# A change to a kernel

A Trainium2 kernel in Tile. Each change is traced through the code before it is run; then its result is given, and at the end why.

## The inputs

From the reference program:

~~~python
D_MODEL = 1024
BATCH = 1
SEQ = 256
DEPTH = 1
N_MEM = 256
HEAD_DIM = 64
N_GMLP_GROUPS = 6
N_FOX_HEADS = 6
N_MEM_HEADS = 4
D_GMLP = N_GMLP_GROUPS * HEAD_DIM
D_FOX = N_FOX_HEADS * HEAD_DIM
D_MEMQ = N_MEM_HEADS * HEAD_DIM
D_MIX = D_GMLP + D_FOX + D_MEMQ
D_IN = 2 * D_GMLP + 3 * D_FOX + N_FOX_HEADS + D_MEMQ
CHUNK = 128
Q_BLOCK = 128
D_FF = 4 * D_MODEL
RMS_EPS = 1e-6
NEG_INF = -1e30
DEPTH_2 = 2
N_MIXERS = 2
A_HEADS = 16
A_KV_HEADS = 2
A_HEAD_DIM = 64
WINDOW = 128
BLOCK = 128
NUM_BUCKETS = 32
MAX_DISTANCE = 128
B_HEADS = 16
Q_LORA = 256
KV_LORA = 128
QK_NOPE = 64
QK_ROPE = 32
V_DIM = 64
ROPE_BASE = 10000.0
D_FF_2 = 2816
EPS = 1e-6
NEG = -1e30
N_A_LAYERS = (DEPTH_2 + 1) // 2
N_B_LAYERS = DEPTH_2 // 2
A_IN_COLS = (A_HEADS + 2 * A_KV_HEADS) * A_HEAD_DIM
B_IN_COLS = Q_LORA + KV_LORA + QK_ROPE
_drawn_inputs = setup_inputs
def setup_inputs(seed=0):
    out = dict(first_inputs(seed))
    for name, value in second_inputs(seed + 1).items():
        if name != "x":
            out[name + "_2"] = value
    return out
def setup_inputs(seed=0):
    import zlib
    import numpy as np
    out = dict(_drawn_inputs(seed))
    spreads = {}
    factors = {'norm_mem': 8.0,
     'gmlp_v_norm': 3.056,
     'ffn_norm1_2': 3.314,
     'mix_norm_2': 3.024,
     'ffn_norm2_2': 3.421,
     'a_q_gain_2': 8.0,
     'a_k_gain_2': 8.0,
     'a_sinks_2': 4.31,
     'b_q_norm_2': 8.0,
     'b_kv_norm_2': 5.047,
     'b_q_gain_2': 8.0,
     'b_k_gain_2': 8.0}
    for name, (base, spread) in spreads.items():
        noise = np.random.default_rng([zlib.crc32(name.encode()), seed]).standard_normal(out[name].shape)
        drawn = base * np.exp(spread * noise) if base else spread * noise
        out[name] = __import__('jax').numpy.asarray(drawn.astype(out[name].dtype))
    for name, factor in factors.items():
        out[name] = (out[name] * factor).astype(out[name].dtype)
    return out
~~~

## The kernel

This version passes the check below. Parts that the changes do not touch are left out, as marked.

~~~python
from contextlib import ExitStack
import numpy as np
import concourse.bass as bass
import concourse.tile as tile
from concourse import mybir
from concourse._compat import with_exitstack
F32 = mybir.dt.float32
F32R = mybir.dt.float32r
BF16 = mybir.dt.bfloat16
I32 = mybir.dt.int32
AF = mybir.ActivationFunctionType
ALU = mybir.AluOpType
AX = mybir.AxisListType
P = 128
T = 256
D = 1024
KT = 8
EPS = 1e-6
NEG = -1e30
CHUNK_COLS = 2048
PART = 1024
STAGGER = 8
DN_CUT = 6
GAINS = ["norm_pre_mix", "norm_post_mix", "norm_pre_ffn", "norm_post_ffn", "norm_mem"]
GAINS2 = ["ffn_norm1_2", "mix_norm_2", "ffn_norm2_2"]
C_GV = 88
C_AQ, C_AK = 91, 92
C_BQN, C_BKVN = 93, 95
C_BQ, C_BK = 96, 97
C_THR = 98
C_BLK = 99
N_COLS = 101
# ... lines 33 to 38 stand in the diff
CW3 = float(np.float32(TWO_PI - CW1 - CW2))
MAGIC = 12582912.0
PI_LO = 3.1415925
@with_exitstack
def block_kernel(ctx: ExitStack, tc: tile.TileContext, a: dict, out: bass.AP, upto: int = 99):
    nc = tc.nc
    pool = lambda name, bufs, **kw: ctx.enter_context(tc.tile_pool(name=name, bufs=bufs, **kw))
    lead = pool("lead", 1)
    wp = pool("wp", 1)
    res = pool("res", 1)
    tp = pool("tp", 2)
    cst = pool("cst", 1)
    sm = pool("sm", 1)
    psp = pool("psp", 8, space=bass.MemoryType.PSUM)
    act, dve, gp, pe = nc.scalar, nc.vector, nc.gpsimd, nc.tensor
    def bank():
        return psp.tile([P, 512], F32, tag="ps", name="ps")
    order = []
    RAW, HL, AHEAD = 3, 6, 4
    class Stream:
        def __init__(self):
            self.nd = self.ns = self.ng = 0
            self.parts, self.hl, self.late = [], {}, None
        def total(self):
            return sum(len(c) for _, c in order)
        def dma(self):
            if self.nd >= len(order):
                return
            ap, cuts = order[self.nd]
            t = wp.tile([P, CHUNK_COLS], F32, tag="raw", bufs=RAW, name=f"raw{self.nd}")
# ... lines 69 to 72 left out
        def split(self, eng=dve):
            i = self.ns
            while len(self.parts) <= i and self.nd < len(order):
                self.dma()
            if i >= len(self.parts):
                return False
            t, n, last = self.parts[i]
            h = wp.tile([P, PART + STAGGER], F32R, tag=f"wh{i % HL}", name=f"wh{i}")
            lo = wp.tile([P, PART + STAGGER], F32R, tag=f"wl{i % HL}", name=f"wl{i}")
            act.copy(h[:, :n], t)
            self.hl[i] = (h, lo)
            self.ns += 1
            self.low(eng)
            self.late = (lo[:, :n], t, h[:, :n], last)
            return True
        def low(self, eng=dve):
            if self.late:
                lo, t, h, last = self.late
                eng.tensor_tensor(out=lo, in0=t, in1=h.bitcast(F32), op=ALU.subtract)
                if last:
                    self.dma()
            self.late = None
        def get(self, ahead=None):
            i = self.ng
            while self.ns < i + 1 + (AHEAD if ahead is None else ahead) and self.split():
                pass
            if self.ns <= i + 2 or self.ns == self.total():
# ... lines 100 to 108 stand in the diff
        for j, k in enumerate(kts):
            c = off + k * n
            s0, s1 = first and j == 0, last and j == len(kts) - 1
            pe.matmul(ps, lhsT=h[:, c:c + m], rhs=x[0][k], start=s0, stop=False)
            pe.matmul(ps, lhsT=h[:, c:c + m], rhs=x[1][k], start=False, stop=False)
            pe.matmul(ps, lhsT=lo[:, c:c + m], rhs=x[0][k], start=False, stop=s1)
    def mm_n(ps, w, off, n, x, tt, kts, first, last):
        h, lo = w
        ts = slice(tt * P, tt * P + P)
        for j, (k, kk) in enumerate(kts):
            c = off + kk * n
            s0, s1 = first and j == 0, last and j == len(kts) - 1
# ... lines 121 to 126 stand in the diff
    xl = [res.tile([P, T], F32R, name=f"xl{k}") for k in range(KT)]
    X = (xh, xl)
    lead.tile([P, 32], F32, name="fill")
    mhalf = lead.tile([P, 32], F32, name="mhalf")
    rbd = lead.tile([P, 3, 64], BF16, name="rbd")
    relb = lead.tile([P, 2, 16], F32, name="relb")
# ... lines 133 to 138 left out
    cols = cst.tile([P, N_COLS], F32, name="cols")
    rows = cst.tile([P, N_ROWS], F32, name="rows")
    posn = cst.tile([P, 2], I32, name="posn")
    gp.memset(mhalf, -0.5)
    ident = kon[:, K_ID:K_ID + P]
# ... lines 144 to 146 left out
    def gcol(i, k):
        return cols[:, i * KT + k:i * KT + k + 1]
    def g2(name, layer):
        return len(GAINS) + 2 * GAINS2.index(name) + layer
    def rstd_pow(dst, src, n):
        gp.tensor_tensor(out=dst, in0=src, in1=mhalf[:, :n], op=ALU.pow)
    def new_acc(tag="acc"):
        return tp.tile([P, T], F32, tag=tag, bufs=2 if tag == "acc" else 1, name=tag)
    def add_sq(acc, k, src):
        if k == 0:
            act.activation(out=acc, in_=src, func=AF.Square)
        else:
            sq = tp.tile([P, T], F32, tag="sq", name="sq")
            act.activation(out=sq, in_=src, func=AF.Square)
            gp.tensor_tensor(out=acc, in0=acc, in1=sq, op=ALU.add)
    def add_sq_gp(acc, k, src):
        sq = acc if k == 0 else tp.tile([P, T], F32, tag="sq", name="sq")
        gp.tensor_tensor(out=sq, in0=src, in1=src, op=ALU.mult)
# ... lines 165 to 169 left out
    def split_plain(h, lo, src):
        act.copy(h, src)
        dve.tensor_tensor(out=lo, in0=src, in1=h.bitcast(F32), op=ALU.subtract)
    def colsum(*accs):
        ps = bank()
        for tt in range(2):
            for i, acc in enumerate(accs):
                pe.matmul(ps[:, tt:tt + 1], lhsT=acc[:, tt * P:tt * P + P], rhs=ones[:, 0:1],
                          start=i == 0, stop=i == len(accs) - 1)
        return ps
    def norm_cols(*accs):
        ps = colsum(*accs)
        ms = sm.tile([P, 2], F32, tag="ms", bufs=3, name="ms")
        dve.tensor_scalar(out=ms, in0=ps[:, 0:2], scalar1=1.0 / D, scalar2=EPS, op0=ALU.mult, op1=ALU.add)
        rs = sm.tile([P, 2], F32, tag="rs", bufs=3, name="rs")
        rstd_pow(rs, ms, 2)
        return ms, rs
    def diag(col2):
        dg = tp.tile([P, T], F32, tag="dg", bufs=1, name="dg")
        for tt in range(2):
            dve.tensor_scalar(out=dg[:, tt * P:tt * P + P], in0=ident, scalar1=col2[:, tt:tt + 1], scalar2=None, op0=ALU.mult)
        return dg
    def bcast_ps(dg):
        ps = bank()
        pe.matmul(ps[:, :T], lhsT=ones, rhs=dg, start=True, stop=True)
        return ps
    def bcast(col2, tag="rb", dg=None):
        ps = bcast_ps(dg if dg is not None else diag(col2))
        rb = tp.tile([P, T], F32, tag=tag, bufs=1, name=tag)
        act.copy(rb, ps[:, :T])
        return rb
    late = []
    def prep(k, g, acc):
        act.activation(out=xh[k], in_=x[k], func=AF.Copy, scale=gcol(g, k))
        if acc is not None:
            add_sq(acc, k, x[k])
        prep_end()
        late.append((k, gcol(g, k)))
    def prep_end():
        while late:
            k, g = late.pop()
            dve.scalar_tensor_tensor(out=xl[k], in0=x[k], scalar=g, in1=xh[k].bitcast(F32), op0=ALU.mult, op1=ALU.subtract)
    def attn_exp(u):
        w0, w1 = u["w"]
        den = sm.tile([P, 2], F32, tag="den", bufs=3, name="den")
        pr = u["pp"].tile([P, w0 + w1], F32, tag="p", name="p")
        nm, scale = u["nm"], u.get("scale")
        for i, sl in enumerate((slice(0, w0), slice(w0, w0 + w1))):
            kw = {} if scale is None else {"scale": scale[i]}
            act.activation(out=pr[:, sl], in_=u["s"][:, sl], func=AF.Exp, bias=nm[:, i:i + 1],
                           accum_out=den[:, i:i + 1], **kw)
# ... lines 221 to 238 left out
        ps = bank()
# ... lines 240 to 251 left out
        st = u["pp"].tile([P, w0 + w1], F32, tag="pt", bufs=2, name="pt")
# ... lines 253 to 260 left out
        ps = opair[0]
# ... lines 262 to 272 left out
    class Pipe:
        def __init__(self, pp, oh, ol):
            self.units, self.n, self.pp, self.oh, self.ol = [], 0, pp, oh, ol
        def add(self, u):
            u["i"] = len(self.units)
            u["pp"] = self.pp
            self.units.append(u)
# ... lines 280 to 285 left out
        def step(self):
            i = self.n
            new, tail, tr, val = self.at(i), self.at(i - 1), self.at(i - 2), self.at(i - 3)
            self.score(i)
            self.score(i + 1)
            if tr:
                attn_t(tr)
            front = new["front"](new, new["ps"]) if new else []
            back = attn_tail(tail) if tail else []
            for op in front[:2] + back[:1] + front[2:4] + back[1:2] + front[4:] + back[2:]:
                op()
            if 1 in opair:
                opair.pop(1)()
            if new:
                attn_exp(new)
            if val:
                attn_o(val, self.oh, self.ol)
            ws.low()
            self.n += 1
            if self.done() and 1 in opair:
                opair.pop(1)()
        def done(self):
            return self.n >= len(self.units) + 3
# ... lines 309 to 315 stand in the diff
            al = [fa.tile([P, T], F32R, name=f"al{j}") for j in range(22)]
            def evac(j, g, u, rb):
                t = tp.tile([P, T], F32, tag="t", name="t")
                dve.tensor_tensor(out=t, in0=g, in1=rb, op=ALU.mult)
                s = ft.tile([P, T], F32, tag="s", name="s")
                act.activation(out=s, in_=t, func=AF.Silu)
# ... lines 322 to 343 stand in the diff
                mm_t(p[:, T:], ws.get(), 0, P, X, range(KT), True, True)
                evac(j, p[:, :T], p[:, T:], rb)
                if extra:
                    extra.pop(0)()
            nacc = new_acc()
            for d in range(KT):
                p = bank()
                for k0, n in ((0, DN_CUT), (DN_CUT, 11 - DN_CUT), (11, DN_CUT), (11 + DN_CUT, 11 - DN_CUT)):
                    mm_t(p[:, :T], ws.get(), 0, P, (ah[k0:], al[k0:]), range(n), k0 == 0, k0 == 11 + DN_CUT)
                t = tp.tile([P, T], F32, tag="t", name="t")
                dve.scalar_tensor_tensor(out=t, in0=p[:, :T], scalar=0.5, in1=rb, op0=ALU.mult, op1=ALU.mult)
                dve.tensor_tensor(out=x[d], in0=x[d], in1=t, op=ALU.add)
                if gnext is None:
                    nc.sync.dma_start(out=out[:, d, :], in_=x[d])
                else:
                    prep(d, gnext, nacc)
                    prep_end()
            return nacc
    def out_proj_start(pipe, oh, ol, sets):
        ps, w, todo = [bank() for _ in range(4)], [], []
        seen = 0
        for ks in sets:
            for d in range(4):
                if not seen:
                    w.append(ws.get(max(0, HL - 2 - d)))
                mm_t(ps[d][:, :T], w[d], 0, P, (oh, ol), ks, not seen, False)
                pipe.done() or pipe.step()
            seen = 1
        while not pipe.done():
            pipe.step()
        return ps, w
    def out_proj(pipe, oh, ol, sets, evac):
        ps, w = out_proj_start(pipe, oh, ol, sets[:-1])
        warm_table(AF.Silu)
        for d in range(KT):
            if d < 4:
                p = ps[d]
                mm_t(p[:, :T], w[d], 0, P, (oh, ol), sets[-1], False, True)
                ws.split()
            else:
                p = bank()
                mm_t(p[:, :T], ws.get(), 0, P, (oh, ol), sum(sets, []), True, True)
            if d == KT - 1:
                ws.low()
            evac(d, p[:, :T])
    def out_proj_add(pipe, oh, ol, sets, gnext):
        nacc = new_acc()
        def evac(d, p):
            dve.tensor_tensor(out=x[d], in0=x[d], in1=p, op=ALU.add)
            prep(d, gnext, nacc)
            if d == KT - 1:
# ... lines 395 to 409 stand in the diff
        dve.tensor_tensor(out=dr, in0=relb[:, 0], in1=relb[:, 1], op=ALU.subtract)
        for part in range(3):
            rt = sm.tile([P, 16], BF16, tag="rt", bufs=2, name="rt")
            dve.tensor_copy(rt, dr)
            for b in range(4):
                dve.tensor_copy(rbd[32 * b:32 * b + 32, part, 16 * b:16 * b + 16], rt[32 * b:32 * b + 32])
            if part < 2:
                dve.tensor_tensor(out=dr, in0=dr, in1=rt, op=ALU.subtract)
    def t5_mask(i, ns, o1):
        qt, sb = (0, i) if i < 4 else (1, i - 4)
        m = 8 // len(ns)
        for j, n in enumerate(ns):
            g = 8 * sb + m * j
            gp.tensor_tensor(out=n, in0=posr[:, None, qt * P:qt * P + P].to_broadcast([P, m, P]),
                             in1=posc[:, g:g + m, None].to_broadcast([P, m, P]), op=ALU.subtract)
            dve.tensor_scalar(out=o1[j], in0=n, scalar1=cols[:, C_THR:C_THR + 1], scalar2=None, op0=ALU.is_ge)
    def t5_mm(o1):
        m = 8 // len(o1)
        ps = bank()
        for g in range(8):
            for part in range(3):
                pe.matmul(ps[:, 64 * g:64 * g + 64], lhsT=o1[g // m][:, g % m, :], rhs=rbd[:, part, :],
                          start=part == 0, stop=part == 2)
        return ps
    def t5_evac(i, ps):
# ... lines 435 to 461 stand in the diff
            src = [a[nm][i, 0], a[nm][i, 1]] if len(a[nm].shape) == 4 else [a[nm][i]]
            for ap in src:
                n = ap.shape[-1]
                cut = cuts.get(nm) or ([DN_CUT * P, n] if nm.startswith("dn") else list(range(PART, n + 1, PART)))
                order.append((ap, cut))
    warm_table(AF.Exp)
    hot = tp.tile([P, 512], BF16, tag="t", name="hot")
    gp.memset(hot, 0.0)
    ph = bank()
    for i in range(N_HOT):
        pe.matmul(ph, lhsT=hot[:, :P], rhs=hot, start=True, stop=True)
    nc.sync.dma_start(out=cols, in_=a["cols"])
    ws.dma()
    for k in range(4):
        nc.sync.dma_start(out=x[k], in_=a["x"][:, k, :])
    ws.dma()
    for k in range(4, KT):
        nc.sync.dma_start(out=x[k], in_=a["x"][:, k, :])
    ws.dma()
# ... lines 481 to 485 left out
    with ExitStack() as es:
        mp = es.enter_context(tc.tile_pool(name="mix", bufs=1))
        pp = es.enter_context(tc.tile_pool(name="mixp", bufs=3))
# ... lines 489 to 492 left out
        uT = [mp.tile([P, T], F32, name=f"uT{i}") for i in range(3)]
        gv = [mp.tile([P, 384], F32, name=f"gv{i}") for i in range(2)]
        fv = [mp.tile([P, 384], F32, name=f"fv{i}") for i in range(2)]
        vm = [mp.tile([P, T], F32, name=f"vm{i}") for i in range(2)]
        oh = [mp.tile([P, T], F32R, name=f"oh{k}") for k in range(KT)]
        ol = [mp.tile([P, T], F32R, name=f"ol{k}") for k in range(KT)]
        wst = mp.tile([P, 6, P], F32, name="wst")
# ... lines 500 to 506 stand in the diff
        def tile_x(dst, ahead=None):
            mm_t(dst, ws.get(ahead), 0, P, X, range(KT), True, True)
        acc = new_acc()
        pf = [bank(), bank()]
        w = ws.get(0)
        for k in range(KT):
            split_to(xh[k], xl[k], x[k], gcol(0, k))
            add_sq_gp(acc, k, x[k])
            if k in (3, 7):
                ws.split()
            if k in (3, 7):
                ws.low()
        for c in range(4):
            for tt in range(2):
                mm_n(pf[tt][:, :390], w, 0, 390, X, tt, [(2 * c, 0), (2 * c + 1, 1)], c == 0, c == 3)
            w = ws.get(min(4, c + 2))
# ... lines 523 to 525 left out
        pq = [bank() for _ in range(3)]
        mm_t(pq[0][:, :T], w, 0, P, X, range(KT), True, True)
        ms_x, rs_x = norm_cols(acc)
        tile_x(pq[0][:, T:])
        dg = diag(rs_x)
        z = sm.tile([P, 2, 6], F32, tag="z", name="z")
        for tt in range(2):
# ... lines 533 to 543 left out
        for tt in range(2):
# ... lines 545 to 548 left out
        macc = new_acc("macc")
# ... lines 550 to 554 left out
        rb = bcast(rs_x, dg=dg)
# ... lines 556 to 605 left out
        pipe = Pipe(pp, oh, ol)
# ... lines 607 to 614 left out
        for i in range(2):
# ... lines 616 to 620 left out
            else:
                _, rs_m = norm_cols(macc)
# ... lines 623 to 637 left out
        for tt in range(2):
# ... lines 639 to 641 left out
        n5 = mp.tile([P, 2, 8, P], I32, tag="ml", name="n5")
        o5 = mp.tile([P, 4, 8, P], BF16, tag="mem", name="o5")
# ... lines 644 to 649 left out
        warm_table(AF.Gelu_apprx_tanh)
        gp.tensor_tensor(out=wst, in0=wst, in1=uone[:, None, :P].to_broadcast([P, 6, P]), op=ALU.mult)
        vs = sm.tile([P, 2, 6], F32, tag="vs", name="vs")
        pu = [bank(), bank()]
        for i in range(3):
            src = pu[i // 2][:, (i % 2) * T:(i % 2) * T + T]
            tile_x(src)
            if i == 0:
                vsq = []
                for tt in range(2):
                    act.activation(out=gv[tt], in_=pg[tt][:, :384], func=AF.Gelu_apprx_tanh, scale=rs_x[:, tt:tt + 1])
                    vsq.append(pp.tile([P, 512], F32, tag="s", bufs=2, name="vsq")[:, :384])
                    act.activation(out=vsq[tt], in_=gv[tt], func=AF.Square)
            pipe.step()
            if i == 0:
                for tt in range(2):
                    dve.tensor_reduce(out=vs[:, tt], in_=vsq[tt].rearrange("p (g d) -> p g d", g=6), axis=AX.X, op=ALU.add)
                dve.tensor_scalar(out=vs, in0=vs, scalar1=1.0 / 64, scalar2=EPS, op0=ALU.mult, op1=ALU.add)
                vr = sm.tile([P, 2, 6], F32, tag="vr", name="vr")
                rstd_pow(vr.rearrange("p a b -> p (a b)"), vs.rearrange("p a b -> p (a b)"), 12)
                for tt in range(2):
                    g3 = gv[tt].rearrange("p (g d) -> p g d", g=6)
                    gp.tensor_tensor(out=g3, in0=g3, in1=vr[:, tt, :, None].to_broadcast([P, 6, 64]), op=ALU.mult)
        for i in range(3):
            src = pu[i // 2][:, (i % 2) * T:(i % 2) * T + T]
# ... lines 675 to 706 stand in the diff
    if upto == 1:
        return dump()
    with ExitStack() as es:
        fa = es.enter_context(tc.tile_pool(name="f1a", bufs=1))
        ft = es.enter_context(tc.tile_pool(name="f1t", bufs=1))
        ah = [fa.tile([P, 2, T], F32R, name=f"ah{j}") for j in range(16)]
        al = [fa.tile([P, 2, T], F32R, name=f"al{j}") for j in range(16)]
        def ev_ff(j, p):
            t = ft.tile([P, 2 * T], F32, tag="t", name="t")
            act.activation(out=t, in_=p, func=AF.Relu)
# ... lines 717 to 738 stand in the diff
            ev_ff(j, p)
            if j == 11:
                _, rs_f = norm_cols(acc)
                r2 = sm.tile([P, 2], F32, tag="r2", name="r2")
                dve.tensor_tensor(out=r2, in0=rs_f, in1=rs_f, op=ALU.mult)
# ... lines 744 to 776 stand in the diff
        bias_b.append(es.enter_context(tc.tile_pool(name="biasb", bufs=1)).tile([P, 16, T], F32, name="biasb"))
        with tc.tile_pool(name="t5", bufs=1) as tp5:
            t5 = list(enumerate(t5, 4))
# ... lines 780 to 786 stand in the diff
                    if 8 <= j < 12:
                        n = tp5.tile([P, 8, P], I32, tag="n", name="n5")
# ... lines 789 to 805 stand in the diff
        pp = es.enter_context(tc.tile_pool(name="swap", bufs=3))
        qT = [mp.tile([P, T], F32, tag="qT", bufs=4, name=f"aq{i}") for i in range(KT)]
        kn = [mp.tile([P, 2, 2, 64], F32, name=f"akn{i}") for i in range(2)]
        kT = [mp.tile([P, T], F32, name=f"akT{i}") for i in range(2)]
        va = [mp.tile([P, P], F32, name=f"av{i}") for i in range(2)]
        oh = [mp.tile([P, T], F32R, name=f"oh{k}") for k in range(KT)]
        ol = [mp.tile([P, T], F32R, name=f"ol{k}") for k in range(KT)]
        rq = mp.tile([P, KT, 2, 2], F32, name="rq")
        ga = mp.tile([P, 32], F32, name="ga")[:, 0:1]
        dve.scalar_tensor_tensor(out=ga, in0=cols[:, C_AQ:C_AQ + 1], scalar=0.125, in1=cols[:, C_AK:C_AK + 1],
                                 op0=ALU.mult, op1=ALU.mult)
        warm_table(AF.Exp)
        w, w2 = ws.get(), ws.get()
        pk = [bank(), bank()]
        for tt in range(2):
            mm_n(pk[tt][:, :T], w, 0, T, X, tt, [(j, j) for j in range(4)], True, False)
            mm_n(pk[tt][:, :T], w2, 0, T, X, tt, [(4 + j, j) for j in range(4)], False, True)
        ms_x, rs_x = norm_cols(acc)
        ex = sm.tile([P, 2], F32, tag="ex", name="ex")
        dve.tensor_scalar(out=ex, in0=ms_x, scalar1=EPS, scalar2=None, op0=ALU.mult)
        ks = sm.tile([P, 2, 2], F32, tag="ks", name="ks")
        for tt in range(2):
            sq = tp.tile([P, T], F32, tag="sq", name="sq")
            act.activation(out=sq[:, :P], in_=pk[tt][:, :P], func=AF.Square)
            dve.tensor_reduce(out=ks[:, tt], in_=sq[:, :P].rearrange("p (h d) -> p h d", h=2), axis=AX.X, op=ALU.add)
# ... lines 831 to 835 left out
        for tt in range(2):
# ... lines 837 to 853 left out
        pipe = Pipe(pp, oh, ol)
# ... lines 855 to 881 left out
            qsq[i] = tp.tile([P, T], F32, tag="sq", name="sq")
# ... lines 883 to 891 left out
        acc = out_proj_add(pipe, oh, ol, [[0, 1, 2, 3], [4, 5], [6, 7]], g2("ffn_norm2_2", 0))
# ... lines 893 to 895 left out
    acc = ffn2(acc, g2("ffn_norm1_2", 1))
# ... lines 897 to 902 left out
        for tt in range(2):
# ... lines 904 to 925 left out
    acc = ffn2(acc, g2("mix_norm_2", 1), [lambda: None] * 5 + [rope_tables])
    if upto == 6:
        return dump()
    with ExitStack() as es:
        mp = es.enter_context(tc.tile_pool(name="mla", bufs=1))
        pp = es.enter_context(tc.tile_pool(name="mlap", bufs=3))
# ... lines 932 to 939 left out
        oh = [mp.tile([P, T], F32R, name=f"oh{k}") for k in range(KT)]
        ol = [mp.tile([P, T], F32R, name=f"ol{k}") for k in range(KT)]
# ... lines 942 to 946 left out
        w, w2 = ws.get(), ws.get()
# ... lines 948 to 953 left out
        sqv = tp.tile([P, T], F32, tag="sq", name="sq")
# ... lines 955 to 959 left out
        w, wk, w2 = ws.get(), ws.get(), ws.get()
# ... lines 961 to 968 left out
        for tt in range(2):
# ... lines 970 to 972 left out
        for tt in range(2):
# ... lines 974 to 985 left out
        csq = tp.tile([P, T], F32, tag="sq", name="sq")
# ... lines 987 to 1011 left out
            s1 = sm.tile([P, 2, 8], F32, tag="s1", bufs=2, name="s1")
# ... lines 1013 to 1041 left out
        def q_rope(b, eng=dve):
# ... lines 1043 to 1065 left out
        pipe = Pipe(pp, oh, ol)
        def head(h, eng=dve):
# ... lines 1068 to 1076 left out
            pipe.add(dict(q=qt_, k=kt_, v=[vb[0][:, 64 * h:64 * h + 64], vb[1][:, 64 * h:64 * h + 64]],
                          w=(P, T), front=front_mla, o=h,
                          scale=[rqb[:, h // 4, 0, h % 4:h % 4 + 1], rqb[:, h // 4, 1, h % 4:h % 4 + 1]]))
# ... lines 1080 to 1155 left out
        acc = out_proj_add(pipe, oh, ol, [[0, 1, 2, 3], [4, 5], [6, 7]], g2("ffn_norm2_2", 1))
# ... lines 1157 to 1159 left out
def _kp(w):
    w = np.asarray(w)
    k, f = w.shape
    return w.reshape(k // P, P, f).transpose(1, 0, 2)
def _tiles(w, per):
    v = _kp(w)
    _, kt, f = v.shape
    n = f // P
    v = v.reshape(P, kt, n, P).transpose(2, 0, 1, 3).reshape(n // per, per, P, kt * P)
    return np.ascontiguousarray(v.transpose(0, 2, 1, 3).reshape(n // per, P, per * kt * P))
def _down(w):
    v = _kp(w)
    _, kt, f = v.shape
    v = v.reshape(P, 2, kt // 2, f // P, P).transpose(3, 1, 0, 2, 4)
    return np.ascontiguousarray(v.reshape(f // P, 2, P, kt // 2 * P))
def _nat(w, parts):
    v = _kp(w)
    _, kt, f = v.shape
    v = v.reshape(P, parts, kt // parts, f).transpose(1, 0, 2, 3)
    return np.ascontiguousarray(v.reshape(parts, P, kt // parts * f))
def _gate_up(g, u):
    g, u = _tiles(g, 1), _tiles(u, 1)
    return np.ascontiguousarray(np.concatenate([g, u], axis=2))
def pack(i):
# ... lines 1184 to 1186 left out
    fm = lambda t: np.ascontiguousarray(t.reshape(T, KT, P).transpose(2, 1, 0))
    o["x"] = fm(i["x"][0])
    o["mem"] = fm(i["mem"][0])
    win, wkv = i["w_in"][0], i["w_mem_kv"][0]
    o["w1q"] = _tiles(win[:, 768:1536], 1)
    o["w1f"] = _nat(win[:, 1536:1926], 4)
    o["w1k"] = _tiles(np.concatenate([win[:, 1926:2182], wkv[:, :256]], axis=1), 2)
# ... lines 1194 to 1202 stand in the diff
            o[f"gu{n}"] = _gate_up(i[f"ffn{f}_wg_2"][layer], i[f"ffn{f}_wu_2"][layer])
            o[f"dn{n}"] = _down(i[f"ffn{f}_wd_2"][layer])
            n += 1
    aw = i["a_w_in_2"][0]
    o["aq"] = _tiles(aw[:, :1024], 2)
    o["akv"] = _nat(aw[:, 1024:], 1)
    o["a_out"] = _tiles(i["a_w_out_2"][0], 2)
    bw = i["b_w_in_2"][0]
    o["bin1"] = np.ascontiguousarray(np.concatenate([_tiles(bw[:, 256:384], 1), _nat(bw[:, 384:416], 1)], axis=2))
    uq = i["b_w_uq_2"][0]
    q = [_nat(np.ascontiguousarray(uq[:, 384 * j:384 * j + 384]), 1) for j in range(4)]
    kv = i["b_w_ukv_2"][0].reshape(128, 16, 2, 64)
    kn, vn = np.ascontiguousarray(kv[:, :, 0]).reshape(1, 128, 1024), np.ascontiguousarray(kv[:, :, 1]).reshape(1, 128, 1024)
    bq = _tiles(bw[:, :256], 1)
    o["bmix"] = np.concatenate([bq[:1], kn], axis=2)
    o["bq1"] = bq[1:]
    o["uqv0"] = np.concatenate([vn[:, :, :512], q[0], q[1]], axis=2)
    o["uqv1"] = np.concatenate([q[2], vn[:, :, 512:], q[3]], axis=2)
    o["b_out"] = _tiles(i["b_w_out_2"][0], 2)
    c = np.zeros((P, N_COLS), f32)
    gains = [i[g][0] for g in GAINS] + [i[g][layer] for g in GAINS2 for layer in range(2)]
    for j, g in enumerate(gains):
        c[:, 8 * j:8 * j + 8] = g.reshape(KT, P).T
    c[:, C_GV:C_GV + 3] = i["gmlp_v_norm"][0].reshape(3, P).T
# ... lines 1227 to 1260 left out
    rb = i["rel_bias_2"]
# ... lines 1262 to 1279 left out
~~~

## The check

Each version is built for the chip and then run in the instruction-level simulator with its race detector on. The run must end, and the outputs must be finite and agree with the reference within bounds. A version can fail by a data race, a semaphore race, a deadlock, NaN or inf, wrong values, a read of memory that it has not written, or a refusal by the build. The simulator fills memory that was never written with NaN and refuses most reads of bytes that still belong to an earlier tile. Tile gives a tile its slot at its first write; tiles of one tag take their slots in the order in which the code first writes them, while other ready work may be reordered; a deadlock over slots is found when the kernel is built.

## Change 1, to the kernel above

~~~diff
--- before.py
+++ after.py
@@ -33,6 +33,7 @@
 R_FORGET, R_SINK, R_QG, R_KG, R_FREQ, N_ROWS = 0, 6, 22, 54, 86, 102
 K_ID, K_U = 0, 128
 N_HOT = 10
+MIX_ORDER = [3, 4, 5, 6, 7, 0, 1, 2]
 TWO_PI = float(2 * np.pi)
 CW1 = 6.28125
 CW2 = float(np.float32(np.round((TWO_PI - CW1) * 2**21) / 2**21))
@@ -100,9 +101,6 @@
                 self.low()
             self.ng += 1
             return self.hl.pop(i)
-        def fill(self):
-            while self.ns < self.ng + HL and self.split(gp):
-                pass
     ws = Stream()
     def mm_t(ps, w, off, n, x, kts, first, last, m=P):
         h, lo = w
@@ -121,6 +119,18 @@
             pe.matmul(ps, lhsT=x[0][k][:, ts], rhs=h[:, c:c + n], start=s0, stop=False)
             pe.matmul(ps, lhsT=x[1][k][:, ts], rhs=h[:, c:c + n], start=False, stop=False)
             pe.matmul(ps, lhsT=x[0][k][:, ts], rhs=lo[:, c:c + n], start=False, stop=s1)
+    def mm_y(banks, w, n, x, kts, first, last):
+        for tt in range(2):
+            for j in range(len(banks[tt])):
+                h, lo = w
+                ts = slice(tt * P, tt * P + P)
+                for i, k in enumerate(kts):
+                    c = (i * len(banks[tt]) + j) * n
+                    s0, s1 = first and i == 0, last and i == len(kts) - 1
+                    ps = banks[tt][j][:, :n]
+                    pe.matmul(ps, lhsT=x[0][k][:, ts], rhs=h[:, c:c + n], start=s0, stop=False)
+                    pe.matmul(ps, lhsT=x[1][k][:, ts], rhs=h[:, c:c + n], start=False, stop=False)
+                    pe.matmul(ps, lhsT=x[0][k][:, ts], rhs=lo[:, c:c + n], start=False, stop=s1)
     ctx.enter_context(tc.manual_schedule())
     x = [res.tile([P, T], F32, name=f"x{k}") for k in range(KT)]
     xh = [res.tile([P, T], F32R, name=f"xh{k}") for k in range(KT)]
@@ -309,7 +319,7 @@
     def warm_table(func):
         t = sm.tile([P, 1], F32, tag="warm", name="warm")
         act.activation(out=t, in_=mhalf[:, 0:1], func=func)
-    def ffn2(acc, gnext, extra=(), start=None, more=()):
+    def ffn2(acc, gnext, extra=(), begun=None):
         extra = list(extra)
         with tc.tile_pool(name="ffa", bufs=1) as fa, tc.tile_pool(name="fft", bufs=2) as ft:
             ah = [fa.tile([P, T], F32R, name=f"ah{j}") for j in range(22)]
@@ -322,22 +332,25 @@
                 f = tp.tile([P, T], F32, tag="f", name="f")
                 dve.tensor_tensor(out=f, in0=u, in1=s, op=ALU.mult)
                 split_plain(ah[j], al[j], f)
-            w, w2 = ws.get(), ws.get()
-            p0, p1 = bank(), bank()
-            lo7, hi = range(KT - 1), [KT - 1]
-            mm_t(p0[:, :T], w, 0, P, X, lo7, True, False)
-            mm_t(p1[:, :T], w2, 0, P, X, lo7, True, False)
-            if start:
-                start()
-            mm_t(p0[:, :T], w, 0, P, X, hi, False, True)
-            mm_t(p1[:, :T], w2, 0, P, X, hi, False, True)
-            p2 = bank()
-            mm_t(p2[:, :T], ws.get(), 0, P, X, range(KT), True, True)
-            ms, rs = norm_cols(acc, *more)
-            mm_t(p2[:, T:], ws.get(), 0, P, X, range(KT), True, True)
-            rb = bcast(rs)
-            evac(0, p0[:, :T], p1[:, :T], rb)
-            evac(1, p2[:, :T], p2[:, T:], rb)
+            if begun:
+                rb = bcast(norm_cols(acc)[1])
+                for j, p in enumerate(begun):
+                    evac(j, p[:, :T], p[:, T:], rb)
+            else:
+                w, w2 = ws.get(), ws.get()
+                p0, p1 = bank(), bank()
+                lo7, hi = range(KT - 1), [KT - 1]
+                mm_t(p0[:, :T], w, 0, P, X, lo7, True, False)
+                mm_t(p1[:, :T], w2, 0, P, X, lo7, True, False)
+                mm_t(p0[:, :T], w, 0, P, X, hi, False, True)
+                mm_t(p1[:, :T], w2, 0, P, X, hi, False, True)
+                p2 = bank()
+                mm_t(p2[:, :T], ws.get(), 0, P, X, range(KT), True, True)
+                ms, rs = norm_cols(acc)
+                mm_t(p2[:, T:], ws.get(), 0, P, X, range(KT), True, True)
+                rb = bcast(rs)
+                evac(0, p0[:, :T], p1[:, :T], rb)
+                evac(1, p2[:, :T], p2[:, T:], rb)
             for j in range(2, 22):
                 p = bank()
                 mm_t(p[:, :T], ws.get(), 0, P, X, range(KT), True, True)
@@ -395,15 +408,38 @@
                 prep_end()
         out_proj(pipe, oh, ol, sets, evac)
         return nacc
-    def y_evac(d, p, y, yacc, gi):
-        if d == KT - 1:
-            sq = tp.tile([P, T], F32, tag="sq", name="sq")
-            act.activation(out=sq, in_=p, func=AF.Square)
-        else:
-            sq = None
-            add_sq(yacc, d, p)
-        act.activation(out=y[d], in_=p, func=AF.Copy, scale=gcol(gi, d))
-        return sq
+    def y_copy(ps, y, ss, tt, h, junk):
+        act.activation(out=junk, in_=ps, func=AF.Square, accum_out=ss[:, h, tt:tt + 1])
+        dve.tensor_copy(y[tt][:, 512 * h:512 * h + 512], ps)
+    def post_scale(rs, r2=None):
+        dg = tp.tile([P, T], F32, tag="dg", bufs=1, name="dg")
+        for tt in range(2):
+            kw = dict(scalar2=None, op0=ALU.mult) if r2 is None else dict(scalar2=r2[:, tt:tt + 1], op0=ALU.mult, op1=ALU.mult)
+            dve.tensor_scalar(out=dg[:, tt * P:tt * P + P], in0=ident, scalar1=rs[:, tt:tt + 1], **kw)
+        return dg
+    class PostAdd:
+        def __init__(self, y, dg, gi, gnext, acc):
+            self.y, self.dg, self.gi, self.gnext, self.acc, self.n = y, dg, gi, gnext, acc, 0
+        def turn(self):
+            d = self.n
+            if d >= KT:
+                return
+            self.n += 1
+            ps = bank()
+            for tt in range(2):
+                pe.matmul(ps[:, tt * P:tt * P + P], lhsT=self.y[tt][:, d * P:d * P + P], rhs=self.dg[:, tt * P:tt * P + P],
+                          start=True, stop=True)
+            dve.scalar_tensor_tensor(out=x[d], in0=ps[:, :T], scalar=gcol(self.gi, d), in1=x[d], op0=ALU.mult, op1=ALU.add)
+            prep(d, self.gnext, self.acc)
+            if d == KT - 1:
+                prep_end()
+        def products(self, outs, w):
+            self.turn()
+            self.turn()
+            for k in range(KT):
+                self.turn()
+                for p, wi in zip(outs, w):
+                    mm_t(p, wi, 0, P, X, [k], k == 0, k == KT - 1)
     def rel_parts():
         gp.memset(rbd, 0.0)
         dr = sm.tile([P, 16], F32, tag="dr", name="dr")
@@ -435,27 +471,12 @@
         dst, o = (bias_a, 32 * i) if i < 4 else (bias_b[0], 32 * (i - 4))
         dve.tensor_tensor(out=dst[:, :, o:o + 32], in0=ps.rearrange("p (s h) -> p h s", h=16),
                           in1=smask[:, None, 32 * i:32 * i + 32].to_broadcast([P, 16, 32]), op=ALU.add)
-    def post_add(y, rb, gnext):
-        def add(d):
-            dve.tensor_tensor(out=y[d], in0=y[d], in1=rb, op=ALU.mult)
-            eng = dve if d < 2 else gp
-            eng.tensor_tensor(out=x[d], in0=x[d], in1=y[d], op=ALU.add)
-            act.activation(out=xh[d], in_=x[d], func=AF.Copy, scale=gcol(gnext, d))
-            late.append((d, gcol(gnext, d)))
-        for d in range(KT):
-            add(d)
-            if d > 1:
-                k, g = late.pop(0)
-                dve.scalar_tensor_tensor(out=xl[k], in0=x[k], scalar=g, in1=xh[k].bitcast(F32), op0=ALU.mult, op1=ALU.subtract)
-        late.reverse()
-        prep_end()
-        return new_acc()
     seq = [("w1f", 0, 4), ("w1q", 0, 6), ("w1k", 0, 2), ("w1m", 0, 1), ("w1v", 0, 2), ("w1u", 0, 3),
-           ("w_out1", 0, 4), ("ff1", 0, 16), ("ff2", 0, 8), ("gu0", 0, 22), ("dn0", 0, 8),
+           ("w_out1", 0, 4), ("ff1", 0, 16), ("ff2", 0, 16), ("gu0", 0, 22), ("dn0", 0, 8),
            ("akv", 0, 1), ("aq", 0, 4), ("a_out", 0, 4), ("gu1", 0, 22), ("dn1", 0, 8),
            ("gu2", 0, 22), ("dn2", 0, 8), ("bin1", 0, 1), ("bmix", 0, 1), ("bq1", 0, 1), ("uqv0", 0, 1), ("uqv1", 0, 1),
            ("b_out", 0, 4), ("gu3", 0, 22), ("dn3", 0, 8)]
-    cuts = {"w1f": [780], "w1v": [768, 1536], "ff2": [1024, 2048], "bin1": [1024, 1280], "uqv0": [512, 1280, 2048],
+    cuts = {"w1f": [780], "w1v": [768, 1536], "bin1": [1024, 1280], "uqv0": [512, 1280, 2048],
             "uqv1": [768, 1280, 2048]}
     for nm, i0, i1 in seq:
         for i in range(i0, i1):
@@ -500,7 +521,8 @@
         bsb = mp.tile([P, 3, P], F32, name="bsb")
         mem_ = mp.tile([P, KT, T], F32, tag="mem", name="mem")
         mem = [mem_[:, k] for k in range(KT)]
-        mh = [mp.tile([P, T], F32R, tag=f"mh{k}", name=f"mh{k}") for k in range(KT)]
+        mh_ = mp.tile([P, KT, T], F32R, tag="mh", name="mh")
+        mh = [mh_[:, k] for k in range(KT)]
         ml_ = mp.tile([P, KT, T], F32R, tag="ml", name="ml")
         ml = [ml_[:, k] for k in range(KT)]
         M = (mh, ml)
@@ -675,32 +697,49 @@
             t = pp.tile([P, 512], F32, tag="s", bufs=2, name="ut")[:, :T]
             dve.tensor_tensor(out=t, in0=src, in1=rb, op=ALU.mult)
             act.activation(out=uT[i], in_=t, func=AF.Gelu_apprx_tanh)
-        for j in range(3):
-            pm = bank()
-            for g in (2 * j, 2 * j + 1):
-                r = slice(64 * (g % 2), 64 * (g % 2) + 64)
-                for tt in range(2):
-                    pe.matmul(pm[r, tt * P:tt * P + P], lhsT=gv[tt][:, 64 * g:64 * g + 64], rhs=wst[:, g, :],
-                              start=True, stop=True)
-            t = tp.tile([P, T], F32, tag="t", name="t")
-            dve.scalar_tensor_tensor(out=t.rearrange("p (c t) -> p c t", c=2), in0=pm[:, :T].rearrange("p (c t) -> p c t", c=2),
-                                     scalar=cols[:, C_GV + j:C_GV + j + 1],
-                                     in1=bsb[:, j:j + 1, :].to_broadcast([P, 2, P]), op0=ALU.mult, op1=ALU.add)
-            f = tp.tile([P, T], F32, tag="f", name="f")
-            gp.tensor_tensor(out=f, in0=t, in1=uT[j], op=ALU.mult)
-            split_plain(oh[j], ol[j], f)
-        yacc = new_acc("macc")
-        ysq = []
-        ys = [mp.tile([P, T], F32, tag=f"mh{k}", name=f"y{k}") for k in range(KT)]
-        out_proj(pipe, oh, ol, [[3, 4, 5, 6, 7], [0, 1, 2]], lambda d, p: ysq.append(y_evac(d, p, ys, yacc, 1)))
-        t5 = [t5_mm([o5[:, 0]])]
-        _, rs_y = norm_cols(yacc, ysq[-1])
-        t5 += [t5_mm([o5[:, i]]) for i in (1, 2)]
-        dg = diag(rs_y)
-        ws.fill()
-        rb = bcast_ps(dg)[:, :T]
-        t5.append(t5_mm([o5[:, 3]]))
-        acc = post_add(ys, rb, 2)
+        def gmlp_out():
+            for j in range(3):
+                pm = bank()
+                for g in (2 * j, 2 * j + 1):
+                    r = slice(64 * (g % 2), 64 * (g % 2) + 64)
+                    for tt in range(2):
+                        pe.matmul(pm[r, tt * P:tt * P + P], lhsT=gv[tt][:, 64 * g:64 * g + 64], rhs=wst[:, g, :],
+                                  start=True, stop=True)
+                t = tp.tile([P, T], F32, tag="t", name="t")
+                dve.scalar_tensor_tensor(out=t.rearrange("p (c t) -> p c t", c=2), in0=pm[:, :T].rearrange("p (c t) -> p c t", c=2),
+                                         scalar=cols[:, C_GV + j:C_GV + j + 1],
+                                         in1=bsb[:, j:j + 1, :].to_broadcast([P, 2, P]), op0=ALU.mult, op1=ALU.add)
+                f = tp.tile([P, T], F32, tag="f", name="f")
+                gp.tensor_tensor(out=f, in0=t, in1=uT[j], op=ALU.mult)
+                split_plain(oh[j], ol[j], f)
+        while not pipe.done():
+            pipe.step()
+        y_ = mp.tile([P, 2, D], F32, tag="mh", name="y")
+        y = [y_[:, tt] for tt in range(2)]
+        ss = sm.tile([P, 2, 2], F32, tag="ss", name="ss")
+        py = [[bank() for _ in range(2)] for _ in range(2)]
+        for i, k in enumerate(MIX_ORDER):
+            if i == 5:
+                gmlp_out()
+                warm_table(AF.Silu)
+            mm_y(py, ws.get(), 512, (oh, ol), [k], i == 0, i == KT - 1)
+        ws.low()
+        for tt in range(2):
+            for h in range(2):
+                junk = pp.tile([P, 512], F32, tag="s", bufs=2, name="junk")
+                y_copy(py[tt][h], y, ss, tt, h, junk)
+        t5 = [t5_mm([o5[:, i]]) for i in range(2)]
+        ms = sm.tile([P, 2], F32, tag="ms", bufs=3, name="ms")
+        dve.tensor_tensor(out=ms, in0=ss[:, 0], in1=ss[:, 1], op=ALU.add)
+        dve.tensor_scalar(out=ms, in0=ms, scalar1=1.0 / D, scalar2=EPS, op0=ALU.mult, op1=ALU.add)
+        rs_y = sm.tile([P, 2], F32, tag="rs", bufs=3, name="rs")
+        rstd_pow(rs_y, ms, 2)
+        t5 += [t5_mm([o5[:, i]]) for i in (2, 3)]
+        dg = post_scale(rs_y)
+        acc = new_acc()
+        w = [ws.get() for _ in range(4)]
+        p = [bank() for _ in range(2)]
+        PostAdd(y, dg, 1, 2, acc).products([b[:, o:o + T] for b in p for o in (0, T)], w)
     def dump():
         for d in range(KT):
             nc.sync.dma_start(out=out[:, d, :], in_=x[d])
@@ -717,22 +756,11 @@
             f = ft.tile([P, 2 * T], F32, tag="f", name="f")
             dve.tensor_tensor(out=f, in0=t, in1=t, op=ALU.mult)
             split_plain(ah[j].rearrange("p a t -> p (a t)"), al[j].rearrange("p a t -> p (a t)"), f)
-        w = [ws.get(), ws.get()]
-        p = [bank(), bank()]
-        for k in range(KT):
-            for i in range(2):
-                mm_t(p[i][:, :T], w[i], 0, P, X, [k], k == 0, k == KT - 1)
-        for i in range(2):
-            t = ft.tile([P, 2 * T], F32, tag="t", name="t")
-            act.activation(out=t[:, :T], in_=p[i][:, :T], func=AF.Relu)
-            f = ft.tile([P, 2 * T], F32, tag="f", name="f")
-            dve.tensor_tensor(out=f[:, :T], in0=t[:, :T], in1=t[:, :T], op=ALU.mult)
-            split_plain(ah[0][:, i], al[0][:, i], f[:, :T])
-        for j in range(1, 16):
-            if j < 5:
-                t5_evac(j - 1, t5[j - 1])
-            if 2 <= j < 2 + KT:
-                add_sq(acc, j - 2, x[j - 2])
+        for j in range(2):
+            ev_ff(j, p[j])
+        for j in range(2, 16):
+            if j < 6:
+                t5_evac(j - 2, t5[j - 2])
             p = bank()
             mm_t(p[:, :T], ws.get(), 0, P, X, range(KT), True, True)
             mm_t(p[:, T:], ws.get(), 0, P, X, range(KT), True, True)
@@ -744,33 +772,37 @@
         AH = [ah[j // 2][:, j % 2] for j in range(32)]
         AL = [al[j // 2][:, j % 2] for j in range(32)]
         n5 = [ft.tile([P, 4, P], I32, tag=g, name="n5") for g in "tf"]
-        ys = [ft.tile([P, T], F32, name=f"y{k}") for k in range(KT)]
+        y = [ft.tile([P, D], F32, name=f"y{tt}") for tt in range(2)]
         half = lambda pl, **kw: pl.tile([P, 4, P], BF16, name="o5", **kw)
         o5 = [[half(ft, tag=f"o5{i}{j}") for j in range(2)] for i in range(2)] + [[half(tp, tag=g) for j in range(2)] for g in "tf"]
-        yacc = new_acc("macc")
-        for d in range(KT):
-            if d < 4:
-                t5_mask(4 + d, n5, o5[d])
-            p = bank()
-            for k0 in range(0, 32, 8):
-                mm_t(p[:, :T], ws.get(), 0, P, (AH[k0:], AL[k0:]), range(8), k0 == 0, k0 == 24)
-            ysq = y_evac(d, p[:, :T], ys, yacc, 3)
-        ws.low()
-        t5 = [t5_mm(o5[0])]
-        ps = colsum(yacc, ysq)
-        t5 += [t5_mm(o5[i]) for i in (1, 2)]
-        r4 = sm.tile([P, 2], F32, tag="r4", name="r4")
-        dve.scalar_tensor_tensor(out=r4, in0=r2, scalar=1.0 / D, in1=r2, op0=ALU.mult, op1=ALU.mult)
-        dve.tensor_tensor(out=r4, in0=r4, in1=ps[:, 0:2], op=ALU.mult)
-        dve.tensor_scalar(out=r4, in0=r4, scalar1=EPS, scalar2=None, op0=ALU.add)
+        ss = sm.tile([P, 2, 2], F32, tag="ss", name="ss")
+        m = sm.tile([P, 2], F32, tag="r4", name="r4")
         fy = sm.tile([P, 2], F32, tag="fy", name="fy")
-        rstd_pow(fy, r4, 2)
-        dve.tensor_tensor(out=fy, in0=fy, in1=r2, op=ALU.mult)
-        dg = diag(fy)
-        ws.fill()
-        rb = bcast_ps(dg)[:, :T]
-        t5.append(t5_mm(o5[3]))
-        acc = post_add(ys, rb, g2("ffn_norm1_2", 0))
+        c2 = sm.tile([P, 2], F32, tag="c2", name="c2")
+        dve.tensor_scalar(out=c2, in0=r2, scalar1=1.0 / D, scalar2=None, op0=ALU.mult)
+        dve.tensor_tensor(out=c2, in0=c2, in1=r2, op=ALU.mult)
+        for h in range(2):
+            py = [[bank()], [bank()]]
+            for i in range(16):
+                if h == 0 and i % 4 == 0:
+                    t5_mask(4 + i // 4, n5, o5[i // 4])
+                mm_y(py, ws.get(), 512, (AH, AL), [2 * i, 2 * i + 1], i == 0, i == 15)
+            if h:
+                ws.low()
+            for tt in range(2):
+                junk = ft.tile([P, 2 * T], F32, tag="tf"[tt], name="junk")
+                y_copy(py[tt][0], y, ss, tt, h, junk)
+        t5 = [t5_mm(o5[i]) for i in range(2)]
+        dve.tensor_tensor(out=m, in0=ss[:, 0], in1=ss[:, 1], op=ALU.add)
+        dve.tensor_tensor(out=m, in0=m, in1=c2, op=ALU.mult)
+        dve.tensor_scalar(out=m, in0=m, scalar1=EPS, scalar2=None, op0=ALU.add)
+        rstd_pow(fy, m, 2)
+        t5 += [t5_mm(o5[i]) for i in (2, 3)]
+        dg = post_scale(fy, r2)
+        acc = new_acc()
+        w = [ws.get() for _ in range(4)]
+        p = [bank() for _ in range(2)]
+        PostAdd(y, dg, 3, g2("ffn_norm1_2", 0), acc).products([b[:, o:o + T] for b in p for o in (0, T)], w)
     if upto == 2:
         return dump()
     with ExitStack() as es:
@@ -780,7 +812,7 @@
             o5 = {}
             def t5_step(j):
                 def f():
-                    if t5 and j > 8:
+                    if t5:
                         t5_evac(*t5.pop(0))
                     if j - 1 in o5:
                         t5.append((j - 1, t5_mm([o5.pop(j - 1)])))
@@ -789,17 +821,7 @@
                         o5[j] = tp5.tile([P, 8, P], BF16, tag="o5", bufs=2, name="o5")
                         t5_mask(j, [n], [o5[j]])
                 return f
-            acc2 = new_acc("macc")
-            def start():
-                for _ in range(2):
-                    t5_evac(*t5.pop(0))
-                sq = [acc, tp5.tile([P, T], F32, name="sq1"), tp5.tile([P, T], F32, name="sq2"), tp5.tile([P, T], F32, name="sq3"),
-                      acc2] + [tp5.tile([P, T], F32, name=f"sq{k}") for k in range(5, KT)]
-                for k in (0, 4, 1, 5, 2, 6, 3, 7):
-                    act.activation(out=sq[k], in_=x[k], func=AF.Square)
-                    if k % 4:
-                        (gp if k < 4 else dve).tensor_tensor(out=sq[k // 4 * 4], in0=sq[k // 4 * 4], in1=sq[k], op=ALU.add)
-            acc = ffn2(acc, g2("mix_norm_2", 0), [t5_step(j) for j in range(8, 16)], start, [acc2])
+            acc = ffn2(acc, g2("mix_norm_2", 0), [t5_step(j) for j in range(4, 16)], p)
         if upto == 3:
             return dump()
         mp = es.enter_context(tc.tile_pool(name="swa", bufs=1))
@@ -1194,9 +1216,10 @@
     o["w1m"] = _nat(wkv[:, 256:512], 1)
     o["w1v"] = _nat(win[:, 384:768], 2)
     o["w1u"] = _tiles(win[:, 0:384], 1)
-    o["w_out1"] = _tiles(i["w_out"][0], 2)
+    o["w_out1"] = np.ascontiguousarray(_kp(i["w_out"][0])[:, MIX_ORDER].reshape(P, 4, 2 * D).transpose(1, 0, 2))
     o["ff1"] = _tiles(i["w_ff1"][0], 2)
-    o["ff2"] = _down(i["w_ff2"][0])
+    v = _kp(i["w_ff2"][0]).reshape(P, 8, 4, 2, 512).transpose(3, 1, 0, 2, 4)
+    o["ff2"] = np.ascontiguousarray(v.reshape(16, P, 2048))
     n = 0
     for layer in range(2):
         for f in (1, 2):
~~~

### Trace

1. The diff, hunk by hunk:
 - `MIX_ORDER` is added: a row-block order for `w_out1`.
 - `Stream.fill` goes; it had capped splitting at `self.ng + HL`.
 - `mm_y` is added: x stationary, weights moving, output [128, 512] per bank.
 - `ffn2` loses `start`/`more` and gains `begun`, two banks that arrive already accumulated.
 - `y_evac` and `post_add` go. `y_copy`, `post_scale` and `PostAdd` come in (tags `dg`, `ps`, and `x`, `xh`, `xl`).
 - `seq`/`cuts`: `ff2` becomes 16 chunks in default halves.
 - `mh` becomes one tile [128, 8, 256], tag `mh`.
 - The mix tail is rewritten: `py` in four banks, `y_` in tag `mh`, `ss`, four `t5` banks, four weight gets, `PostAdd`.
 - The first feed-forward starts from `p`; its down product uses `mm_y`, then the same tail with `c2` and `r2`.
 - The T5 steps run from 4 instead of 8, and `begun=p`.
 - `pack` lays out `w_out1` and `ff2` anew.

2. Is the `w_out1` layout what `mm_y` indexes? A chunk holds two row blocks of 1024 columns; a 1024-column part is one block. With one k and two banks per half, c = 0 and 512. Part i is row block `MIX_ORDER[i]`, matching `[k]`. There are 4 chunks, 8 parts and 8 trips. This closes.

3. Is `ff2` right? `reshape(P, 8, 4, 2, 512).transpose(3, 1, 0, 2, 4)` gives, per half h, 8 chunks of 4 row blocks by 512 columns. A part of 1024 columns is two blocks. Trip i=0 reads k=0,1; i=7 reads 14,15; i=15 reads 30,31. Two halves of 16 trips use 32 parts, which is 16 chunks times two. Indexing agrees.

4. Do the norm values agree? `y_copy` sums squares of the raw product into `ss[:, h, tt]`, and all four entries are written before the add. In the first tail, `ms` becomes sum/D + EPS, and `dg` is diag(rs). `PostAdd` forms y^T times that diagonal, then multiplies by `gcol` and adds x. In the second, m = sum·r2²/D + EPS and the diagonal is fy·r2, the old factor. The operands are fp32, with one PSUM input per DVE operation. No wrong value appears here.

5. Do PSUM banks run out? `py` holds four while `gmlp_out` rotates one. In the tail `t5` holds four and `p` two, leaving two for the turns. Write order is t5 (4), turn0, turn1, turn2, p0, p1: p0 takes the eighth, and p1 needs turn0's bank, freed by the DVE add into x[0]. Then turns use the remaining two. In `ffn2`, four `t5`, two `begun`, one norm and one broadcast make eight. Slots are taken from a free pool, so the count itself suffices. Banks close.

6. T5 steps: steps 4 to 7 evacuate the four held pairs (4..7), step 8 masks, step 9 multiplies, step 10 evacuates 8, and step 13 evacuates 11. Twelve extras fit the 20 trips of `range(2, 22)`.

7. Do the weight slots hold for `w = [ws.get() for _ in range(4)]`? Call the first part g. A part i lives in tag `wh{i % HL}` with HL = 6, in pool `wp` with one buffer. `get` runs `while self.ns < i + 1 + (AHEAD if ahead is None else ahead) and self.split()` with AHEAD = 4.
 - get(g): split until ns = g+5.
 - get(g+1): ns = g+6, so parts g to g+5 fill the six slots.
 - get(g+2): ns = g+7, so part g+6 is split into `wh{g % 6}`, the slot of w[0].
 - get(g+3): ns = g+8, so part g+7 goes into the slot of w[1].
 `split` returns False only when the order is exhausted; the first tail has nearly all weights left.

8. Who releases the slot of w[0]? Its last readers are the matmuls in `products`, all emitted after the list is built. `act.copy(h[:, :n], t)` for part g+6 must therefore wait for w[0]'s matmul at k=7. A wait alone is harmless when those matmuls need nothing that has to come after that copy. `w, wk, w2 = ws.get(), ws.get(), ws.get()` in the MLA part also reaches slot g early, but `X` there was already produced when it is issued.

9. Here, what do the matmuls of w[0] need? `mm_t(p, wi, 0, P, X, [k], ...)` reads `xh[k]` and `xl[k]`. They are written in `prep`, called from `turn`: `act.activation(out=xh[k], in_=x[k], func=AF.Copy, scale=gcol(g, k))`. That activation is emitted after the copy of part g+6 on the same engine. The Trainium skill's PSUM page states that ScalarE's queue is strict FIFO. So:
 - ACT: copy(g+6) waits for PE's last matmul on w[0];
 - PE: the matmul on w[0], k=0, waits for xh[0];
 - xh[0] sits on ACT behind copy(g+6).
 The ring is closed.
 VectorE joins it: `low` for part g+6, emitted during the split of g+7, writes `wl{g % 6}`, also held by w[0], ahead of the x[0] add.

10. Could the scheduler move `prep` ahead of the blocked copy? Other ready work may be reordered in general, but the body runs under `tc.manual_schedule()`, which points to code order per engine. `out_proj_start` holds four weights while ScalarE work is still to come and caps with `ws.get(max(0, HL - 2 - d))`: ahead 4, 3, 2, 1, so ns stays at g+5. The removed `fill` also stopped at `ng + HL`. Both guards fit an in-order engine. The new list has neither.

11. The second tail repeats the same four uncapped gets with `gu0` parts, so it would meet the same ring. The SBUF tags exchange equal sizes (`mh` 8 KiB for 8 KiB, `y` 2 × 4 KiB for 8 × 1 KiB), so space does not come first.

12. Weighing: layouts, norms, banks and T5 order hold. The four uncapped gets ask ScalarE to overwrite w[0]'s slot before it makes the `xh` that w[0]'s matmuls need. In code order this is certain and is met when the kernel is built. The remaining doubt is whether reordering under the manual schedule lets `prep` pass. The forecast is a deadlock over the `wh` slots.

Verdict before the run: it deadlocks (chance of passing: 14 in 100).

### Result

The version deadlocked.

~~~text
DeadlockException: Deadlock detected!
Tile wh37_1627 (needed by I-1629, InstTensorCopy from kernel.py::83) is waiting for a slot of tag 'wh1' of pool 'wp' (bufs=1); all of that tag's slots are held by wh31_1393.
Tile raw28_1863 (needed by I-1864, InstDMACopy from kernel.py::70) is waiting for a slot of tag 'raw' of pool 'wp' (bufs=3); all of that tag's slots are held by raw25_1466, raw26_1497, raw27_1631.
If the tiles on a line above must be live at the same time, raise bufs= for their tag or give some of them another tag.
  line 1298, in kernel: with tile.TileContext(nc) as tc:
~~~

## Trying a fix

Steps 7 to 9 found the ring: `ff1` starts at part 31, so wh37 is part g+6 and wh31 is w[0]; raw28 waits behind it. Step 11 names the twin. Both lists need the cap of `out_proj_start`, which holds ns at g+5.

A second fault sits behind it. `products` keeps both halves of one bank open across k. The second half's start at k=0 clears the bank's written-bits, as the Trainium skill's PSUM page states, so the first half's k=1 product overwrites its k=0 sum. The halves need separate turns: four banks do not fit beside `t5` and the turns.

~~~diff
--- before.py
+++ after.py
@@ -439,6 +439,8 @@
             for k in range(KT):
                 self.turn()
-                for p, wi in zip(outs, w):
+                for p, wi in zip(outs[::2], w[::2]):
                     mm_t(p, wi, 0, P, X, [k], k == 0, k == KT - 1)
+            for p, wi in zip(outs[1::2], w[1::2]):
+                mm_t(p, wi, 0, P, X, range(KT), True, True)
     def rel_parts():
         gp.memset(rbd, 0.0)
@@ -738,5 +740,5 @@
         dg = post_scale(rs_y)
         acc = new_acc()
-        w = [ws.get() for _ in range(4)]
+        w = [ws.get(max(0, HL - 2 - d)) for d in range(4)]
         p = [bank() for _ in range(2)]
         PostAdd(y, dg, 1, 2, acc).products([b[:, o:o + T] for b in p for o in (0, T)], w)
@@ -801,5 +803,5 @@
         dg = post_scale(fy, r2)
         acc = new_acc()
-        w = [ws.get() for _ in range(4)]
+        w = [ws.get(max(0, HL - 2 - d)) for d in range(4)]
         p = [bank() for _ in range(2)]
         PostAdd(y, dg, 3, g2("ffn_norm1_2", 0), acc).products([b[:, o:o + T] for b in p for o in (0, T)], w)
~~~

The gets run 4, 3, 2 and 1 parts ahead, so parts 31 to 35 fill slots 1 to 5 and no copy overwrites a held weight. The second halves start only once the first halves have finished; their start clears bits, not data. Bank and space totals are unchanged. The remaining risk is another value or slot fault in the long rewritten tails. A pass is likely. Chance of passing: 83 in 100.

The patched version passed the check.

The run confirms the patched version as a whole: the slot ring is gone and the outputs agree. It was not run on a chip. No hunk ran alone, so the second tail's cap and the `products` regrouping are not proven separately; the wrong sum was never shown by a run. The patch cures both faults and gives up a part of the interleaving: the odd halves' products come only after the last turn. The sentence "The halves need separate turns" is too strict: as far as the written-bits rule goes, a start on the even half's first matmul alone would keep the sums right with the interleaving, because the odd half's first product would then find its bits clear and overwrite.

## Why change 1 failed

A list of held weights must not let `get` split past the free slots before the other operand's producer is emitted, when the split and that producer share an in-order engine; this follows from HL = 6, one buffer per tag, and code order on ScalarE. Before the change, `post_add` emitted the `xh` activations ahead of the two gets, and `fill` stopped at `ng + HL`.

The written-bits rule is separate: two accumulation groups open at once in one bank and the same 32-partition quadrant cannot both start with a clear. Earlier, the two groups interleaved over k had a bank each.

On a chip. The build stops while the instructions are being ordered, so no program exists and nothing reaches a chip.

The trace in hindsight. The verdict before the run was right. Steps 7 to 9 decided it, and the message settles step 10's doubt about reordering.

Step 5's count of banks holds, but its "Banks close" leaves out the written bits, and step 4's "No wrong value appears here" does not reach `products`. Step 12 is false where it lists the banks among the things that hold: two groups share each bank of `p` and both start at `k == 0`. The failing version never ran so far, so this rests on the code and the rule; the patched version finishes one half of a bank before it starts the other.

Step 11's second ring was not run; the patched version caps it too.

To carry over. When a change takes several streamed weights at once before emitting the work that makes their other operand, count how far each get splits ahead against the slots. Where it interleaves groups, check whether two that are open at once share a PSUM bank and quadrant and both start with a clear.
